# A change to a kernel

A Trainium2 kernel in raw Bass. Each change is traced through the code before it is run; then its result is given, and at the end why.

## The inputs

From the reference program:

~~~python
D_MODEL = 1024
BATCH = 1
SEQ = 512
DEPTH = 2
N_MEM = 256
EPS = 1e-6
ROPE_THETA = 10000.0
QB = 128
NSA_HEADS = 8
NSA_KV = 2
NSA_HPG = NSA_HEADS // NSA_KV
HEAD_DIM = 64
CMP_LEN = 32
CMP_STRIDE = 16
SLC_LEN = 64
SLC_TOPN = 8
WINDOW = 256
FORCE_BONUS = 1000.0
GLA_HEADS = 4
GLA_DK = 64
GLA_DV = 128
GLA_RANK = 16
GLA_TAU = 16.0
GLA_CHUNK = 64
SG_CHUNK = 128
SG_GROUPS = 8
SG_WIDTH = 2 * D_MODEL
SG_GW = SG_WIDTH // SG_GROUPS
X_HEADS = 4
X_HD = D_MODEL // X_HEADS
N_EXPERTS = 16
N_GROUPS = 4
EPG = N_EXPERTS // N_GROUPS
TOP_K = 2
D_EXPERT = 384
N_EVEN = (DEPTH + 1) // 2
N_ODD = DEPTH // 2
NSA_QW = NSA_HEADS * HEAD_DIM
NSA_KVW = NSA_KV * HEAD_DIM
GLA_QKW = GLA_HEADS * GLA_DK
GLA_VW = GLA_HEADS * GLA_DV
HYB_SIZES = (NSA_QW, NSA_KVW, NSA_KVW, NSA_KVW, NSA_KVW, NSA_KVW, NSA_KVW, 3 * NSA_HEADS,
             GLA_QKW, GLA_QKW, GLA_VW, GLA_RANK, GLA_VW)
HYB_IN = sum(HYB_SIZES)
HYB_SPLITS = tuple(int(s) for s in np.cumsum(HYB_SIZES)[:-1])
~~~

The reference program's inputs, by name, type and shape:

~~~text
x: float32 [1, 512, 1024]
mem: float32 [1, 256, 1024]
positions: int32 [1, 512]
norm_mix: float32 [2, 1024]
norm_xattn: float32 [2, 1024]
norm_mem: float32 [2, 1024]
norm_ffn: float32 [2, 1024]
hyb_w_in: float32 [1, 1024, 2856]
hyb_w_out: float32 [1, 1024, 1024]
nsa_qnorm: float32 [1, 64]
nsa_knorm: float32 [1, 3, 64]
nsa_cmp_pe: float32 [1, 2, 32, 64]
nsa_cmp_w1: float32 [1, 2, 2048, 64]
nsa_cmp_w2: float32 [1, 2, 64, 64]
nsa_gate_b: float32 [1, 24]
gla_wa2: float32 [1, 16, 256]
gla_ba: float32 [1, 256]
gla_onorm: float32 [1, 128]
sg_w_in: float32 [1, 1024, 4096]
sg_ln_g: float32 [1, 2048]
sg_ln_b: float32 [1, 2048]
sg_ws: float32 [1, 8, 128, 128]
sg_bs: float32 [1, 8, 128]
sg_w_out: float32 [1, 2048, 1024]
x_wq: float32 [2, 1024, 1024]
x_wkv: float32 [2, 1024, 2048]
x_wo: float32 [2, 1024, 1024]
x_qnorm: float32 [2, 256]
x_knorm: float32 [2, 256]
router_w: float32 [1024, 16]
router_b: float32 [16]
moe_w_in: float32 [2, 16, 1024, 768]
moe_w_out: float32 [2, 16, 384, 1024]
~~~

## The kernel

This version passes the check below. Parts that the changes do not touch are left out, as marked.

~~~python
from contextlib import ExitStack
import numpy as np
import concourse.bass as bass
from concourse import mybir
F32 = mybir.dt.float32
F32R = mybir.dt.float32r
I32 = mybir.dt.int32
ACT = mybir.ActivationFunctionType
ALU = mybir.AluOpType
AX = mybir.AxisListType
P = 128
D = 1024
S = 512
T = S // P
KD = D // P
DEPTH = 2
N_MEM = 256
MT = N_MEM // P
# ... lines 19 to 22 left out
HEADS, KVH, HD = 8, 2, 64
HPG = HEADS // KVH
CMP_LEN, CMP_STRIDE = 32, 16
N_CMP = (S - CMP_LEN) // CMP_STRIDE + 1
# ... lines 27 to 29 left out
GH, GDK, GDV, GRANK, GTAU, GCH = 4, 64, 128, 16, 16.0, 64
# ... lines 31 to 35 left out
XH, XHD = 4, 256
# ... lines 37 to 52 left out
class Core:
    def __init__(self, nc, ctx, a):
        self.nc, self.ctx, self.a = nc, ctx, a
        self.turn, self.taken = 0, 0
        self.banks = [[self.sem(f"phase{b}_{i}") for i in range(PHASE_SEMS)] for b in range(2)]
        sb, sem = self.sb, self.sem
        self.x = sb(ctx, "x_res", [P, T, D])
        self.ident = sb(ctx, "ident", [P, P])
# ... lines 61 to 63 left out
        self.psum = [ctx.enter_context(nc.psum_tensor(f"bank{b}", [P, GC], F32)) for b in range(8)]
# ... lines 65 to 72 left out
    def sb(self, ctx, name, shape, dt=F32):
        return ctx.enter_context(self.nc.sbuf_tensor(name, shape, dt))
    def split_pair(self, ctx, name, k=KD, n=S):
        return (self.sb(ctx, f"{name}_hi", [P, k, n], F32R), self.sb(ctx, f"{name}_lo", [P, k, n], F32R))
    def clear_outputs(self, sp, zeros):
        for b in range(2 * S // P, SLOTS // P):
            sp.dma_start(self.y_dram[b * P:(b + 1) * P, :], zeros).then_inc(self.cleared, 16)
        sp.wait_ge(self.cleared, 16 * (SLOTS // P - 2 * S // P))
    def sem(self, name):
        return self.ctx.enter_context(self.nc.semaphore(name))
    def phase(self):
        self.turn += 1
        self.taken = 0
        if self.turn > 1:
            last = self.banks[self.turn % 2]
            self.nc.gpsimd.sem_clear(range(last[0].num, last[-1].num + 1))
    def psem(self, name):
        s = self.banks[(self.turn + 1) % 2][self.taken]
        self.taken += 1
        return s
# ... lines 93 to 97 left out
    def load(self, sp, upto):
        while self.asked < min(upto, len(self.groups)):
            n = self.asked
            srcs, cols = self.groups[n]
            for h in range(2):
                if n:
                    sp.wait_ge(self.lo_done[h], n)
                sp.dma_start(self.stage[h][:, :, :cols], srcs[h]).then_inc(self.landed[h], 16)
            self.asked += 1
# ... lines 107 to 126 left out
    def split_next_hi(self, act):
        if self.n_hi < self.asked:
            self.split_hi(act, self.n_hi)
    def split_next_lo(self, dve):
        if self.n_lo < self.asked:
            self.split_lo(dve, self.n_lo)
    def product(self, pe, n, feature_major, banks, hi, lo, tiles=T, first=True, last=True, k0=0):
        cols = self.groups[n][1]
        for h in range(2):
            pe.wait_ge(self.lo_done[h], n + 1)
            for b in range(cols // P if feature_major else tiles):
                for kk in range(KH):
                    k = k0 + KH * h + kk
                    for term, (x_part, w_part) in enumerate(((hi, self.w_hi[h]), (hi, self.w_lo[h]), (lo, self.w_hi[h]))):
                        start = first and h == 0 and kk == 0 and term == 0
                        stop = last and h == 1 and kk == KH - 1 and term == 2
                        if feature_major:
                            ins = pe.matmul(banks[b][:, :tiles * P], w_part[:, kk, b * P:(b + 1) * P],
                                            x_part[:, k, :tiles * P], start=start, stop=stop)
                        else:
                            ins = pe.matmul(banks[b][:, :cols], x_part[:, k, b * P:(b + 1) * P],
                                            w_part[:, kk, :cols], start=start, stop=stop)
            ins.then_inc(self.used[h], 1)
    def done(self, engine, n):
        engine.wait_ge(self.used[1], n + 1)
# ... lines 152 to 168 stand in the diff
            pool.memset(m.causal[:, :], 0.0).then_inc(made, 1)
            pool.memset(m.beyond[:, :], 0.0).then_inc(made, 1)
            pool.wait_ge(made, 3)
            pool.affine_select(out=m.ident[:, :], in_=m.ident[:, :], compare_op=ALU.not_equal, fill=1.0,
                               base=0, pattern=[[-1, P]], channel_multiplier=1).then_inc(made, 1)
            pool.affine_select(out=m.causal[:, :], in_=m.causal[:, :], compare_op=ALU.is_ge, fill=NEG,
                               base=0, pattern=[[-1, P]], channel_multiplier=1).then_inc(made, 1)
# ... lines 176 to 184 stand in the diff
        junk = m.sb(c, f"{name}_sq", [P, 2, D])
        ms = m.sb(c, f"{name}_ms", [P, tiles])
        root = m.sb(c, f"{name}_root", [P, tiles])
        rstd = m.sb(c, f"{name}_rstd", [P, tiles])
        gain_in, squared, mean, rooted, normed, turned, hi_out, lo_out, dve_c, stored = (
            m.psem(f"{name}_{s}") for s in ("gain_in", "squared", "mean", "rooted", "normed", "turned",
                                           "hi_out", "lo_out", "dve", "stored"))
        gb = m.sb(c, f"{name}_gain_row", [P, D]) if plain is not None else None
# ... lines 193 to 198 stand in the diff
                else:
                    sp.dma_start(gb[:, :], gain.partition_broadcast(P)).then_inc(gain_in, 16)
                    for t in range(tiles):
                        sp.wait_ge(normed, t + 1)
                        sp.dma_start(h_dram[t * P:(t + 1) * P, :], xn[:, t, :]).then_inc(stored, 16)
                    sp.wait_ge(stored, 16 * tiles)
            @block.scalar
            def _(act):
                def take_root(t):
# ... lines 208 to 213 stand in the diff
                        take_root(t - 1)
                take_root(tiles - 1)
                if plain is None:
                    m.split_next_hi(act)
                if plain is None:
                    act.wait_ge(gain_in, 16)
                for k in range(KD):
                    act.wait_ge(turned, k + 1)
                    if plain is None:
                        act.activation(hi[:, k, :tiles * P], m.psum[k][:, :tiles * P], ACT.Copy,
                                       scale=g[:, k:k + 1]).then_inc(hi_out, 1)
                    elif k % 2 == 0:
                        act.activation(plain[:, k, :tiles * P], m.psum[k][:, :tiles * P], ACT.Copy).then_inc(hi_out, 1)
            @block.vector
# ... lines 228 to 233 stand in the diff
                        dve.tensor_scalar(xn[:, t, :], src[:, t, :], rstd[:, t:t + 1], None, ALU.mult).then_inc(normed, 1)
                    else:
                        if t == 0:
                            dve.wait_ge(gain_in, 16)
                        dve.scalar_tensor_tensor(out=xn[:, t, :], in0=src[:, t, :], scalar=rstd[:, t:t + 1],
                                                 in1=gb[:, :], op0=ALU.mult, op1=ALU.mult).then_inc(normed, 1)
                for t in range(tiles):
                    dve.wait_ge(squared, t + 1)
                    dve.tensor_scalar(ms[:, t:t + 1], ms[:, t:t + 1], 1.0 / D, EPS, ALU.mult, ALU.add).then_inc(mean, 1)
# ... lines 243 to 254 left out
                else:
                    for k in range(1, KD, 2):
                        dve.wait_ge(turned, k + 1)
                        dve.tensor_copy(plain[:, k, :tiles * P], m.psum[k][:, :tiles * P]).then_inc(lo_out, 1)
            @block.tensor
            def _(pe):
                for t in range(tiles):
                    pe.wait_ge(normed, t + 1)
                    for k in range(KD):
                        ins = pe.transpose(m.psum[k][:, t * P:(t + 1) * P], xn[:, t, k * P:(k + 1) * P], m.ident[:, :])
                        if t == tiles - 1:
                            ins.then_inc(turned, 1)
def store_x(m, out):
    m.phase()
    stored = m.psem("x_stored")
    with m.nc.Block() as block:
        @block.sync
        def _(sp):
            for t in range(T):
                sp.dma_start(out[0, t * P:(t + 1) * P, :], m.x[:, t, :]).then_inc(stored, 16)
            sp.wait_ge(stored, 16 * T)
# ... lines 276 to 285 left out
def hybrid_projection(m, outputs, first, hi, lo):
# ... lines 287 to 289 left out
    out_act, out_dve = m.psem("proj_out_act"), m.psem("proj_out_dve")
# ... lines 291 to 293 left out
    with nc.Block() as block:
        @block.sync
        def _(sp):
            m.load(sp, first + len(kinds) + 1)
        @block.tensor
        def _(pe):
            for j, (fm, _) in enumerate(kinds):
                if j >= 2:
                    pe.wait_ge(out_act, sum(k[1] // 2 for k in kinds[:j - 1]))
                    pe.wait_ge(out_dve, sum(k[1] // 2 for k in kinds[:j - 1]))
                m.product(pe, first + j, fm, [bank(j, b) for b in range(4)], hi, lo)
        def read_out(engine, copy, j, b):
# ... lines 306 to 309 left out
            elif j == 1:
                parts = ps[:, :].rearrange("p (w kv c) -> p w kv c", w=2, kv=2)
                copy(qk[:, b, HEADS:, :].rearrange("p (w g) d -> p w (g d)", w=2), parts[:, :, 0, :])
                copy(v_sw[:, b, :, :], parts[:, :, 1, :]).then_inc(engine, 1)
# ... lines 314 to 347 left out
def nsa_prepare(m, c, qk, kvc):
# ... lines 349 to 361 left out
    with ExitStack() as t:
# ... lines 363 to 405 left out
        with nc.Block() as block:
# ... lines 407 to 433 left out
            def _(pool):
                pool.memset(w1[:, :, :, :], 0.0).then_inc(zeroed, 1)
                pool.memset(w2[:, :, :], 0.0).then_inc(zeroed, 1)
                pool.memset(vbd[:, :, :, :], 0.0).then_inc(zeroed, 1)
                pool.memset(kcT[:, :], 0.0).then_inc(zeroed, 1)
            @block.vector
            def _(dve):
# ... lines 441 to 459 left out
                for kv in range(2):
                    if kv:
                        dve.wait_ge(hidden, 1)
                    for lh in range(2):
                        src = kvc[:, kv, lh * 16:lh * 16 + 16 * N_CMP].rearrange("p (c l) -> p l c", l=16)
# ... lines 465 to 549 left out
        (gb_in, masks, gated, g_lin, dve_c, subbed, exped, normed, turned, kept, out_ps) = (
            m.psem(f"cmp_{s}") for s in ("gb_in", "masks", "gated", "g_lin", "dve", "subbed",
                                         "exped", "normed", "turned", "kept", "out_ps"))
# ... lines 553 to 555 left out
            def _(sp):
                sp.dma_start(gate_b[:, :], a["nsa_gate_b"][0].partition_broadcast(P)).then_inc(gb_in, 16)
            @block.gpsimd
            def _(pool):
                pool.memset(cmask[:, :, :], 0.0).then_inc(masks, 1)
                pool.memset(cone[:, :, :], 1.0).then_inc(masks, 1)
                pool.wait_ge(masks, 2)
                for tile_, fill in ((cmask, NEG), (cone, 0.0)):
                    pool.affine_select(out=tile_[:, :, :], in_=tile_[:, :, :], compare_op=ALU.is_ge, fill=fill,
                                       base=-(CMP_LEN - 1), pattern=[[P, T], [-CMP_STRIDE, CP]],
                                       channel_multiplier=1).then_inc(masks, 1)
# ... lines 567 to 589 left out
            def _(act):
                act.wait_ge(subbed, 1)
                act.activation(cp[:, :, :, :, :], cs[:, :, :, :, :], ACT.Exp).then_inc(exped, 1)
                act.wait_ge(g_lin, 1)
                act.activation(gate[:, :, :, :].rearrange("p t h b -> p (t h b)"),
                               ga[:, :, :].rearrange("p t c -> p (t c)"), ACT.Sigmoid).then_inc(gated, 1)
                for g in range(KVH):
                    act.wait_ge(turned, g + 1)
                    act.activation(cpT[:, g], m.psum[6 + g][:, :].rearrange("p (i t) -> p i t", i=T), ACT.Copy).then_inc(kept, 1)
# ... lines 599 to 636 left out
def nsa_attention(m, qkT, kcT, vbd, v_sw, ga, mix):
    nc = m.nc
    units = [(i, br, h) for i in range(T) for br in range(2) for h in range(HPG)]
    NU = len(units)
# ... lines 641 to 643 left out
    with ExitStack() as t:
# ... lines 645 to 647 left out
        prob = m.sb(t, "prob", [P, 2, 2, S])
        probT = m.sb(t, "probT", [P, 2, S])
        nmax = m.sb(t, "nmax", [P, 2, 2])
        sums = m.sb(t, "sums", [P, 2, KVH, HPG])
# ... lines 652 to 654 left out
        (zeroed, dve_c, maxed, exped, turned, kept_act, kept_dve, summed, scaled, combined) = (
            m.psem(f"attn_{s}") for s in ("zeroed", "dve", "maxed", "exped", "turned", "kept_act",
                                          "kept_dve", "summed", "scaled", "combined"))
        scored = [m.psem(f"attn_scored{g}") for g in range(KVH)]
        with nc.Block() as block:
            @block.sync
            def _(sp):
                sp.wait_ge(zeroed, 1)
                m.clear_outputs(sp, zeros[:, :])
            @block.tensor
            def _(pe):
                def score(u):
                    i, br, h = units[u]
                    kt = keys(u)
                    for g in range(KVH):
                        half = slice(g * HD, (g + 1) * HD)
                        ins = pe.matmul(m.psum[2 * (u % 2) + g][:, 0:len(kt) * P], qkT[half, h, i * P:(i + 1) * P],
                                        qkT[half, 4 + br, kt[0] * P:(kt[-1] + 1) * P], start=True, stop=True)
                        ins.then_inc(scored[g], 1)
# ... lines 674 to 697 left out
            def _(act):
                def exp(u):
# ... lines 700 to 706 left out
                    for e in range(2):
                        act.activation(prob[:, u % 2, e, 0:w], m.psum[2 * (u % 2) + e][:, 0:w], ACT.Exp,
                                       bias=nmax[:, u % 2, e:e + 1],
                                       accum_out=sums[:, br, e, h:h + 1]).then_inc(exped, 1)
# ... lines 711 to 718 left out
            def _(dve):
                link = Chain(dve, dve_c).link
                def maximum(u):
# ... lines 722 to 765 left out
def gla(m, gqk, gv, gr, al, mix):
# ... lines 767 to 770 left out
    with ExitStack() as t:
# ... lines 772 to 774 left out
        keep = m.sb(t, "keep", [P, GCH])
# ... lines 776 to 798 left out
        def read_scores(dve, f):
            for h in (2 * f, 2 * f + 1):
                for p in range(2):
                    half = slice(p * GCH, (p + 1) * GCH)
                    src = m.psum[h % 2][half, :].rearrange("p (i c) -> p i c", i=T)[:, :, p * GCH:(p + 1) * GCH]
# ... lines 804 to 808 left out
        with nc.Block() as block:
            @block.sync
            def _(sp):
                sp.dma_start(wa[0:GRANK, :], a["gla_wa2"][0]).then_inc(small_in, 16)
                sp.dma_start(wa[GRANK:GRANK + 1, :], a["gla_ba"]).then_inc(small_in, 16)
                sp.dma_start(og[:, :], a["gla_onorm"][0].partition_broadcast(P)).then_inc(small_in, 16)
# ... lines 815 to 894 left out
            def _(act):
# ... lines 896 to 907 left out
                for f in range(NF):
                    act.wait_ge(d_ks, f + 1)
                    act.activation(ks[:, :, :], ks[:, :, :], ACT.Exp).then_inc(e_ks, 1)
# ... lines 911 to 916 left out
                for i in range(T):
                    act.wait_ge(o_done, i + 1)
                    act.activation(o[:, i, :], m.psum[4 + i][:, :], ACT.Copy).then_inc(o_k, 1)
# ... lines 920 to 922 left out
            def _(dve):
# ... lines 924 to 933 left out
                dve.wait_ge(exped, 1)
# ... lines 935 to 1001 left out
def split_transpose(m, name, src, hi, lo):
    m.phase()
    turned, hi_out, lo_out = (m.psem(f"{name}_{s}") for s in ("turned", "hi_out", "lo_out"))
    with m.nc.Block() as block:
        @block.tensor
        def _(pe):
            for k in range(KD):
                for t in range(T):
                    ins = pe.transpose(m.psum[k][:, t * P:(t + 1) * P], src[:, t, k * P:(k + 1) * P], m.ident[:, :])
                ins.then_inc(turned, 1)
        @block.scalar
        def _(act):
            m.split_next_hi(act)
            for k in range(KD):
                act.wait_ge(turned, k + 1)
                act.activation(hi[:, k, :], m.psum[k][:, :], ACT.Copy).then_inc(hi_out, 1)
        @block.vector
        def _(dve):
            m.split_next_lo(dve)
            for k in range(KD):
                dve.wait_ge(hi_out, k + 1)
                dve.tensor_tensor(lo[:, k, :], m.psum[k][:, :], hi[:, k, :], ALU.subtract).then_inc(lo_out, 1)
def linear_residual(m, name, first, n_cols, parts):
    m.phase()
    added = m.psem(f"{name}_added")
# ... lines 1027 to 1033 left out
    with m.nc.Block() as block:
        @block.sync
        def _(sp):
            m.load(sp, first + total + 1)
        @block.scalar
        def _(act):
            for j in range(total):
                m.split_hi(act, first + j)
        @block.tensor
        def _(pe):
            for n in range(n_cols):
                if n >= 2:
                    pe.wait_ge(added, T * (n - 1))
                for q, (hi, lo) in enumerate(parts):
                    m.product(pe, first + n * len(parts) + q, False, m.psum[4 * (n % 2):4 * (n % 2) + 4], hi, lo,
                              first=q == 0, last=q == len(parts) - 1)
        @block.vector
        def _(dve):
            for j in range(total):
                m.split_lo(dve, first + j)
                done = j - 1
# ... lines 1055 to 1061 stand in the diff
        with ExitStack() as c2:
# ... lines 1063 to 1082 stand in the diff
def project_heads(m, name, first, n_groups, normed, tiles, hi, lo, out, ms):
    m.phase()
    nc = m.nc
    out_act, out_dve = m.psem(f"{name}_out_act"), m.psem(f"{name}_out_dve")
    hpg = GC // XHD
    n_normed = normed // GC
    with ExitStack() as t:
        junk = m.sb(t, f"{name}_junk", [P, GC])
        with nc.Block() as block:
            @block.sync
            def _(sp):
                m.load(sp, first + n_groups + 1)
            @block.tensor
            def _(pe):
                for n in range(n_groups):
                    if n >= 2:
                        pe.wait_ge(out_act, tiles * min(n - 1, n_normed))
                        if n - 1 > n_normed:
                            pe.wait_ge(out_dve, tiles * (n - 1))
                        else:
                            pe.wait_ge(out_dve, tiles * (n - 1))
                    m.product(pe, first + n, False, m.psum[4 * (n % 2):4 * (n % 2) + 4], hi, lo, tiles=tiles)
            @block.scalar
            def _(act):
                m.split_hi(act, first)
                for n in range(n_groups):
# ... lines 1109 to 1113 left out
                    for i in range(tiles):
                        for h in range(hpg):
                            ins = act.activation(junk[:, h * XHD:(h + 1) * XHD],
                                                 m.psum[4 * (n % 2) + i][:, h * XHD:(h + 1) * XHD], ACT.Square,
                                                 accum_out=ms[:, i, n * hpg + h:n * hpg + h + 1])
                        ins.then_inc(out_act, 1)
                        act.wait_ge(out_act, n * tiles + i + 1)
            @block.vector
            def _(dve):
                m.split_lo(dve, first)
                for n in range(n_groups):
# ... lines 1125 to 1127 left out
                    for i in range(tiles):
                        if n < n_normed:
                            dve.wait_ge(out_act, n * tiles + i + 1)
                        dve.tensor_copy(out[:, i, n * GC:(n + 1) * GC], m.psum[4 * (n % 2) + i][:, :]).then_inc(out_dve, 1)
def norm_heads(m, name, src, tiles, gain, scale, ms, dst):
    m.phase()
    nc = m.nc
    g_in, mean, rooted, normed, turned, out_act, out_dve, dve_c = (
        m.psem(f"{name}_{s}") for s in ("g_in", "mean", "rooted", "normed", "turned", "out_act", "out_dve", "dve"))
    with ExitStack() as t:
        g = m.sb(t, f"{name}_g", [P, XHD])
        root = m.sb(t, f"{name}_root", [P, tiles * XH])
        with nc.Block() as block:
            @block.sync
            def _(sp):
                sp.dma_start(g[:, :], gain.partition_broadcast(P)).then_inc(g_in, 16)
            @block.scalar
            def _(act):
                act.wait_ge(mean, 1)
                act.activation(root[:, :], ms[:, :, :].rearrange("p t h -> p (t h)"), ACT.Sqrt).then_inc(rooted, 1)
                for k in range(0, KD, 2):
                    act.wait_ge(turned, k + 1)
                    act.activation(dst[:, k, :], m.psum[k][:, 0:tiles * P], ACT.Copy).then_inc(out_act, 1)
            @block.vector
            def _(dve):
                link = Chain(dve, dve_c).link
                dve.tensor_scalar(ms[:, :, :], ms[:, :, :], 1.0 / XHD, EPS, ALU.mult, ALU.add).then_inc(mean, 1)
# ... lines 1155 to 1158 left out
                for i in range(tiles):
# ... lines 1160 to 1163 left out
                    ins.then_inc(normed, 1)
                for k in range(1, KD, 2):
                    dve.wait_ge(turned, k + 1)
                    dve.tensor_copy(dst[:, k, :], m.psum[k][:, 0:tiles * P]).then_inc(out_dve, 1)
            @block.tensor
            def _(pe):
                pe.wait_ge(normed, tiles)
                for k in range(KD):
                    for i in range(tiles):
                        ins = pe.transpose(m.psum[k][:, i * P:(i + 1) * P], src[:, i, k * P:(k + 1) * P], m.ident[:, :])
                    ins.then_inc(turned, 1)
def cross_attend(m, name, qT, kT, v, o_hi, o_lo):
    m.phase()
# ... lines 1177 to 1186 stand in the diff
        with nc.Block() as block:
            @block.tensor
# ... lines 1189 to 1266 stand in the diff
    with ExitStack() as c:
        kT = m.sb(c, f"{nm}_kT", [P, KD, N_MEM])
        v = m.sb(c, f"{nm}_kv", [P, MT, 2 * D])
# ... lines 1270 to 1285 stand in the diff
        with ExitStack() as c2:
            q = m.sb(c2, f"{nm}_q", [P, T, D])
            ms = m.sb(c2, f"{nm}_qms", [P, T, XH])
            hi, lo = m.split_pair(c2, f"{nm}_h")
            norm_transpose(m, f"{nm}_nx", m.x, a["norm_xattn"][layer], T, hi, lo)
            project_heads(m, f"{nm}_q", first + 4, 2, D, T, hi, lo, q, ms)
            norm_heads(m, f"{nm}_qn", q, T, a["x_qnorm"][layer], XHD ** -0.5, ms, qT)
        o_hi, o_lo = m.split_pair(c, f"{nm}_o")
        cross_attend(m, f"{nm}_at", qT, kT, v[:, :, D:2 * D], o_hi, o_lo)
        linear_residual(m, f"{nm}_wo", first + 6, 2, [(o_hi, o_lo)])
def sgu_layer(m, layer, first):
# ... lines 1297 to 1299 left out
    with ExitStack() as c:
# ... lines 1301 to 1304 left out
        with ExitStack() as c2:
            hi, lo = m.split_pair(c2, "h_sg")
# ... lines 1307 to 1314 left out
            (read, small_in, ws_in, ws_masked, mean, squared, varied, rooted, dve_c, centred, gained, turned) = (
                m.psem(f"sg_{s}") for s in ("read", "small_in", "ws_in", "ws_masked", "mean", "squared", "varied",
                                           "rooted", "dve", "centred", "gained", "turned"))
            with nc.Block() as block:
                @block.sync
                def _(sp):
                    sp.dma_start(ws[:, :, :], a["sg_ws"][0].rearrange("g t s -> t g s")).then_inc(ws_in, 16)
                    m.load(sp, first + NGR)
                    sp.dma_start(g[:, :], a["sg_ln_g"][0].partition_broadcast(P)).then_inc(small_in, 16)
                    sp.dma_start(b[:, :], a["sg_ln_b"][0].partition_broadcast(P)).then_inc(small_in, 16)
                    sp.dma_start(bsr[:, :, :], a["sg_bs"][0].partition_broadcast(P)).then_inc(small_in, 16)
                    m.load(sp, first + 2 * NGR + 1)
                    sp.wait_ge(small_in, 48)
                @block.gpsimd
                def _(pool):
                    pool.wait_ge(ws_in, 16)
                    pool.affine_select(out=ws[:, :, :], in_=ws[:, :, :], compare_op=ALU.is_ge, fill=0.0, base=0,
                                       pattern=[[0, SGG], [-1, P]], channel_multiplier=1).then_inc(ws_masked, 1)
                    pool.wait_ge(small_in, 48)
                    for i in range(T):
                        pool.wait_ge(centred, i + 1)
                        pool.tensor_tensor(v[:, i, :], v[:, i, :], g[:, :], ALU.mult).then_inc(gained, 1)
                @block.tensor
                def _(pe):
# ... lines 1339 to 1344 left out
                    for q in range(2):
                        for j in range(4):
                            ins = pe.transpose(m.psum[q][:, j * P:(j + 1) * P], ws[:, 4 * q + j, :], m.ident[:, :])
                        ins.then_inc(turned, 1)
                @block.scalar
                def _(act):
                    m.split_hi(act, first)
                    for n in range(2 * NGR):
                        m.split_hi(act, first + n + 1)
                        if n == NGR:
                            act.wait_ge(mean, 1)
                            for i in range(T):
                                if i:
                                    act.wait_ge(squared, i)
                                act.activation(junk[:, :], v[:, i, :], ACT.Square, bias=nmean[:, i:i + 1],
                                               accum_out=var[:, i:i + 1]).then_inc(squared, 1)
# ... lines 1361 to 1363 left out
                        for t in range(4):
                            ps = m.psum[4 * (n % 2) + t][:, :]
                            if n < NGR:
                                act.activation(v[:, t, n * GC:(n + 1) * GC], ps, ACT.Gelu_apprx_tanh,
                                               accum_out=vsum[:, t, n:n + 1]).then_inc(read, 1)
                            else:
                                act.activation(uT[:, 4 * (n - NGR) + t, :], ps, ACT.Gelu_apprx_tanh).then_inc(read, 1)
                    for q in range(2):
                        act.wait_ge(turned, q + 1)
# ... lines 1373 to 1400 left out
        mixed, biased, gated, split, lo_out = (m.psem(f"sg_{s}") for s in ("mixed", "biased", "gated", "split", "lo_out"))
        with nc.Block() as block:
            @block.tensor
            def _(pe):
                for k in range(KU):
                    if k >= 8:
                        pe.wait_ge(biased, k - 7)
                    for i in range(T):
                        ins = pe.matmul(m.psum[k % 8][:, i * P:(i + 1) * P], v[:, i, k * P:(k + 1) * P],
                                        wsT[:, k * SGG // KU, :], start=True, stop=True)
                    ins.then_inc(mixed, 1)
            @block.vector
            def _(dve):
                for k in range(KU):
                    dve.wait_ge(mixed, k + 1)
                    dve.tensor_tensor(m.psum[k % 8][:, :].rearrange("p (i t) -> p i t", i=T),
                                      m.psum[k % 8][:, :].rearrange("p (i t) -> p i t", i=T),
                                      bsr[:, k * SGG // KU, :].unsqueeze(1).to_broadcast([P, T, P]), ALU.add).then_inc(split, 1)
                    dve.wait_ge(split, k + 1)
                    dve.tensor_tensor(uT[:, k, :], uT[:, k, :], m.psum[k % 8][:, :], ALU.mult).then_inc(biased, 1)
            @block.scalar
            def _(act):
                for k in range(KU):
                    act.wait_ge(biased, k + 1)
                    act.activation(um_hi[:, k, :], uT[:, k, :], ACT.Copy).then_inc(gated, 1)
            @block.gpsimd
            def _(pool):
                for k in range(KU):
                    pool.wait_ge(gated, k + 1)
                    pool.tensor_tensor(um_lo[:, k, :], uT[:, k, :], um_hi[:, k, :], ALU.subtract).then_inc(lo_out, 1)
                pool.wait_ge(lo_out, KU)
# ... lines 1432 to 1434 left out
    nc, a, nm = m.nc, m.a, f"r{layer}"
# ... lines 1436 to 1441 left out
        ones, before = tile("ones", [P, P]), tile("before", [P, P])
# ... lines 1443 to 1458 left out
        be, ebf = tile("be", [P, NB, NE]), tile("ebf", [P, NB + 1])
        (ins_in, made, dve_c, logits, maxed, exped, counted, counts, zeroed, slots_at) = (m.psem(f"{nm}_{s}") for s in (
            "ins_in", "made", "dve", "logits", "maxed", "exped", "counted", "counts", "zeroed", "slots_at"))
# ... lines 1462 to 1464 left out
            def _(sp):
                sp.dma_start(rw[:, :, :], a["router_w"].rearrange("(k p) e -> p k e", p=P)).then_inc(ins_in, 16)
                sp.dma_start(rb[:, :], a["router_b"].partition_broadcast(P)).then_inc(ins_in, 16)
                sp.wait_ge(made, 1)
                with nc.allow_non_contiguous_dma(reason="a small table of slots"):
                    sp.dma_start(idx_dram.rearrange("(b p) o -> p (b o)", p=P), zeros_i[:, :]).then_inc(zeroed, 16)
                sp.wait_ge(zeroed, 16)
# ... lines 1472 to 1512 left out
            def _(act):
                act.wait_ge(maxed, 1)
                act.activation(pr[:, :, :], lg[:, :, :], ACT.Exp).then_inc(exped, 1)
# ... lines 1516 to 1580 left out
def moe_experts(m, layer, meta, h_dram, idx_dram, y_dram):
    m.phase()
    nc, a, nm = m.nc, m.a, f"e{layer}"
# ... lines 1584 to 1588 left out
    gate_ps, up_ps, turn_ps, act_ps, y_ps = m.psum[0], m.psum[1], m.psum[2:4], m.psum[4], m.psum[5:7]
    with ExitStack() as t:
        wi = [m.sb(t, f"{nm}_wi{q}", [P, KC, 2 * DE]) for q in range(CI)]
        wi_hi, wi_lo = ([m.sb(t, f"{nm}_wi_{s}{q}", [P, KC, 2 * DE], F32R) for q in range(CI)] for s in ("hi", "lo"))
# ... lines 1593 to 1609 left out
        with nc.Block() as block:
# ... lines 1611 to 1679 left out
            def _(act):
# ... lines 1681 to 1685 left out
                def split_in(b, q):
                    act.wait_ge(wi_in[q], b * 16 + 16)
                    act.activation(wi_hi[q][:, :, :], wi[q][:, :, :], ACT.Copy).then_inc(wi_his[q], 1)
                def run_block(b, more):
# ... lines 1690 to 1697 left out
                    act.activation(auT[:, :, :], act_ps[:, 0:DE].rearrange("p (f t) -> p f t", f=CO), ACT.Copy).then_inc(aT_out, 1)
# ... lines 1699 to 1702 left out
                    act.activation(y[:, 0:GC], y_ps[0][:, :], ACT.Copy).then_inc(y_act, 1)
# ... lines 1704 to 1718 left out
            def _(dve):
# ... lines 1720 to 1728 left out
                def run_block(b, more):
# ... lines 1730 to 1740 left out
                    dve.tensor_copy(y[:, GC:D], y_ps[1][:, :]).then_inc(y_dve, 1)
# ... lines 1742 to 1749 left out
def moe_combine(m, layer, slot_i, wgt, y_dram):
    m.phase()
    nc = m.nc
    with ExitStack() as t:
        yg = m.sb(t, f"c{layer}_y", [P, 2 * T, D])
        got = [m.sem(f"c{layer}_got{j}") for j in range(2 * T)]
        added = m.psem(f"c{layer}_added")
# ... lines 1757 to 1759 left out
            def _(pool):
                for j in order:
                    pool.indirect_dma_start(out=yg[:, j, :], out_offset=None, in_=y_dram,
                                            in_offset=bass.IndirectOffsetOnAxis(ap=slot_i[:, j:j + 1], axis=0)).then_inc(got[j], 16)
            @block.vector
            def _(dve):
                for n, j in enumerate(order):
                    dve.wait_ge(got[j], 16)
                    if n:
                        dve.wait_ge(added, n)
                    dve.scalar_tensor_tensor(out=m.x[:, j % T, :], in0=yg[:, j, :], scalar=wgt[:, j:j + 1],
                                             in1=m.x[:, j % T, :], op0=ALU.mult, op1=ALU.add).then_inc(added, 1)
def moe(m, layer):
    nm = f"moe{layer}"
    h_dram = m.nc.dram_tensor(f"{nm}_h", [S, D], F32).ap()
# ... lines 1775 to 1786 left out
def build_trunk(nc, a, out, parts="all"):
    with ExitStack() as ctx:
# ... lines 1789 to 1796 left out
        if parts in ("all", "hyb"):
            add("hyb", a["hyb_w_in"][0], [(O_QA, O_KC), (O_KS, O_GA), (O_KC, O_KS), (O_QB, O_VB), (O_VB, O_AL),
                                          (O_R, O_END), (O_GA, O_QB), (O_AL, O_R)])
            add("hyb_out", a["hyb_w_out"][0], two)
        for layer in range(DEPTH):
            if layer == 1 and parts in ("all", "sgu"):
                add("sgu", a["sg_w_in"][0], eight[4:] + eight[:4])
                add("sgu_out", a["sg_w_out"][0], two)
            if parts == "all" or parts == f"x{layer}":
                add(f"x{layer}", a["x_wkv"][layer], four)
# ... lines 1807 to 1823 stand in the diff
            elif layer == 1 and "sgu" in at:
                sgu_layer(m, layer, at["sgu"])
            if f"x{layer}" in at:
                cross_attention(m, layer, at[f"x{layer}"])
            if parts == "all" or parts == f"moe{layer}":
                moe(m, layer)
        store_x(m, out)
_INS = ["x", "mem", "positions", "norm_mix", "norm_xattn", "norm_mem", "norm_ffn", "hyb_w_in", "hyb_w_out",
# ... lines 1832 to 1850 left out
~~~

## The check

Each version is built for the chip and then run in the instruction-level simulator with its race detector on. The run must end, and the outputs must be finite and agree with the reference within bounds. A version can fail by a data race, a semaphore race, a deadlock, NaN or inf, wrong values, a read of memory that it has not written, or a refusal by the build. The simulator fills memory that was never written with NaN and refuses most reads of bytes that still belong to an earlier tile.

## Change 1, to the kernel above

~~~diff
--- before.py
+++ after.py
@@ -152,17 +152,10 @@
 def setup(m):
     m.phase()
     nc, ctx = m.nc, m.ctx
-    loaded = m.x_loaded = m.psem("x_loaded")
     made = m.psem("consts_made")
     m.causal = m.sb(ctx, "causal_neg", [P, P])
     m.beyond = m.sb(ctx, "beyond_neg", [P, P])
     with nc.Block() as block:
-        @block.sync
-        def _(sp):
-            for t in range(T):
-                sp.dma_start(m.x[:, t, :], m.a["x"][0, t * P:(t + 1) * P, :]).then_inc(loaded, 16)
-            m.load(sp, 1)
-            sp.wait_ge(loaded, 16 * T)
         @block.gpsimd
         def _(pool):
             pool.memset(m.ident[:, :], 0.0).then_inc(made, 1)
@@ -176,9 +169,10 @@
             pool.affine_select(out=m.beyond[:, :], in_=m.beyond[:, :], compare_op=ALU.is_gt, fill=NEG,
                                base=0, pattern=[[1, P]], channel_multiplier=-1).then_inc(made, 1)
             pool.wait_ge(made, 6)
-def norm_transpose(m, name, src, gain, tiles, hi, lo, plain=None, h_dram=None):
+def norm_transpose(m, name, src, gain, tiles, hi, lo, plain=None, h_dram=None, source=None):
     m.phase()
     nc = m.nc
+    loaded = m.psem(f"{name}_loaded")
     with ExitStack() as c:
         xn = m.sb(c, f"{name}_xn", [P, tiles, D])
         g = m.sb(c, f"{name}_gain", [P, KD])
@@ -193,6 +187,10 @@
         with nc.Block() as block:
             @block.sync
             def _(sp):
+                if source is not None:
+                    for t in range(tiles):
+                        sp.dma_start(src[:, t, :], source[t * P:(t + 1) * P, :]).then_inc(loaded, 16)
+                    m.load(sp, 1)
                 if plain is None:
                     with nc.allow_non_contiguous_dma(reason="one gain per partition"):
                         sp.dma_start(g[:, :], gain.rearrange("(k p) -> p k", p=P)).then_inc(gain_in, 16)
@@ -208,6 +206,8 @@
                     act.wait_ge(mean, t + 1)
                     act.activation(root[:, t:t + 1], ms[:, t:t + 1], ACT.Sqrt).then_inc(rooted, 1)
                 for t in range(tiles):
+                    if source is not None:
+                        act.wait_ge(loaded, 16 * (t + 1))
                     act.activation(junk[:, t % 2], src[:, t, :], ACT.Square, accum_out=ms[:, t:t + 1])\
                        .then_inc(squared, 1)
                     if t:
@@ -228,6 +228,8 @@
             def _(dve):
                 link = Chain(dve, dve_c).link
                 def normalize(t):
+                    if source is not None:
+                        dve.wait_ge(loaded, 16 * (t + 1))
                     dve.wait_ge(rooted, t + 1)
                     link(dve.reciprocal(rstd[:, t:t + 1], root[:, t:t + 1]))
                     if plain is None:
@@ -1055,7 +1057,7 @@
                 if done >= 0 and done % len(parts) == len(parts) - 1:
                     add(dve, done)
             add(dve, total - 1)
-def hybrid_layer(m, first, mix_out=None):
+def hybrid_layer(m, first):
     a = m.a
     with ExitStack() as c:
         mix = m.sb(c, "mix", [P, T, D])
@@ -1063,20 +1065,12 @@
             outputs = qk, v_sw, kvc, gqk, gv, gr, ga, al = projection_outputs(m, c2)
             with ExitStack() as c3:
                 hi, lo = m.split_pair(c3, "h_mix0")
-                norm_transpose(m, "mix0", m.x, a["norm_mix"][0], T, hi, lo)
+                norm_transpose(m, "mix0", m.x, a["norm_mix"][0], T, hi, lo, source=a["x"][0])
                 hybrid_projection(m, outputs, first, hi, lo)
             with ExitStack() as c3:
                 qkT, kcT, vbd = nsa_prepare(m, c3, qk, kvc)
                 nsa_attention(m, qkT, kcT, vbd, v_sw, ga, mix)
             gla(m, gqk, gv, gr, al, mix)
-        if mix_out is not None:
-            m.phase(); s = m.psem("mixdbg")
-            with m.nc.Block() as block:
-                @block.sync
-                def _(sp):
-                    for t in range(T):
-                        sp.dma_start(mix_out[t * P:(t + 1) * P, :], mix[:, t, :]).then_inc(s, 16)
-                    sp.wait_ge(s, 64)
         hi, lo = m.split_pair(c, "mixT")
         split_transpose(m, "mix0o", mix, hi, lo)
         linear_residual(m, "hyb_out", first + 8, 2, [(hi, lo)])
@@ -1177,10 +1171,13 @@
     nc = m.nc
     HH = XHD // P
     units = [(h, i) for h in range(XH) for i in range(T)]
+    NU = len(units)
+    RING, AHEAD = 4, 3
+    score_ps, turn_ps, out_ps = m.psum[0:4], m.psum[4:6], m.psum[6:8]
     (scored, maxed, exped, normed, turned, kept, summed, o_hi_out, o_lo_out, dve_c) = (m.psem(f"{name}_{s}") for s in (
         "scored", "maxed", "exped", "normed", "turned", "kept", "summed", "o_hi_out", "o_lo_out", "dve"))
     with ExitStack() as t:
-        prob = m.sb(t, f"{name}_prob", [P, 2, N_MEM])
+        prob = m.sb(t, f"{name}_prob", [P, RING, N_MEM])
         pT = m.sb(t, f"{name}_pT", [P, 2, MT, S])
         nmax = m.sb(t, f"{name}_nmax", [P, len(units)])
         sums = m.sb(t, f"{name}_sums", [P, len(units)])
@@ -1189,78 +1186,82 @@
             def _(pe):
                 def score(u):
                     h, i = units[u]
-                    if u >= 2:
-                        pe.wait_ge(exped, u - 1)
+                    if u >= RING:
+                        pe.wait_ge(exped, u - RING + 1)
                     for d in range(HH):
-                        ins = pe.matmul(m.psum[u % 2][:, 0:N_MEM], qT[:, HH * h + d, i * P:(i + 1) * P], kT[:, HH * h + d, :],
-                                        start=d == 0, stop=d == HH - 1)
+                        ins = pe.matmul(score_ps[u % RING][:, 0:N_MEM], qT[:, HH * h + d, i * P:(i + 1) * P],
+                                        kT[:, HH * h + d, :], start=d == 0, stop=d == HH - 1)
                     ins.then_inc(scored, 1)
-                score(0)
+                for u in range(AHEAD):
+                    score(u)
                 for u, (h, i) in enumerate(units):
-                    if u + 1 < len(units):
-                        score(u + 1)
                     pe.wait_ge(normed, u + 1)
                     if u >= 2:
                         pe.wait_ge(kept, u - 1)
                     for j in range(MT):
-                        ins = pe.transpose(m.psum[2 + u % 2][:, j * P:(j + 1) * P], prob[:, u % 2, j * P:(j + 1) * P], m.ident[:, :])
+                        ins = pe.transpose(turn_ps[u % 2][:, j * P:(j + 1) * P], prob[:, u % RING, j * P:(j + 1) * P], m.ident[:, :])
                     ins.then_inc(turned, 1)
+                    if u + AHEAD < NU:
+                        score(u + AHEAD)
                     if i == T - 1:
                         pe.wait_ge(kept, u + 1)
-                        if h >= 2:
-                            pe.wait_ge(o_lo_out, HH * (h - 1))
                         for d in range(HH):
+                            if h:
+                                pe.wait_ge(o_lo_out, HH * (h - 1) + d + 1)
                             for j in range(MT):
-                                ins = pe.matmul(m.psum[4 + 2 * (h % 2) + d][:, :], v[:, j, h * XHD + d * P:h * XHD + (d + 1) * P],
+                                ins = pe.matmul(out_ps[d][:, :], v[:, j, h * XHD + d * P:h * XHD + (d + 1) * P],
                                                 pT[:, h % 2, j, :], start=j == 0, stop=j == MT - 1)
                             ins.then_inc(summed, 1)
             @block.scalar
             def _(act):
-                def keep(u):
-                    h, i = units[u]
+                def exp(u):
+                    act.wait_ge(maxed, u + 1)
+                    if u >= RING:
+                        act.wait_ge(turned, u - RING + 1)
+                    act.activation(prob[:, u % RING, :], score_ps[u % RING][:, 0:N_MEM], ACT.Exp, bias=nmax[:, u:u + 1],
+                                   accum_out=sums[:, u:u + 1]).then_inc(exped, 1)
+                def output(h):
+                    for d in range(HH):
+                        act.wait_ge(summed, HH * h + d + 1)
+                        act.activation(o_hi[:, HH * h + d, :], out_ps[d][:, :], ACT.Copy).then_inc(o_hi_out, 1)
+                for u in range(AHEAD - 1):
+                    exp(u)
+                for u, (h, i) in enumerate(units):
+                    if u + AHEAD - 1 < NU:
+                        exp(u + AHEAD - 1)
                     act.wait_ge(turned, u + 1)
                     if h >= 2 and i == 0:
                         act.wait_ge(summed, HH * (h - 1))
                     act.activation(pT[:, h % 2, :, i * P:(i + 1) * P],
-                                   m.psum[2 + u % 2][:, 0:MT * P].rearrange("p (j t) -> p j t", j=MT), ACT.Copy).then_inc(kept, 1)
-                def output(h):
-                    for d in range(HH):
-                        act.wait_ge(summed, HH * h + d + 1)
-                        act.activation(o_hi[:, HH * h + d, :], m.psum[4 + 2 * (h % 2) + d][:, :], ACT.Copy).then_inc(o_hi_out, 1)
-                m.split_next_hi(act)
-                for u, (h, i) in enumerate(units):
-                    act.wait_ge(maxed, u + 1)
-                    if u >= 2:
-                        act.wait_ge(turned, u - 1)
-                    act.activation(prob[:, u % 2, :], m.psum[u % 2][:, 0:N_MEM], ACT.Exp, bias=nmax[:, u:u + 1],
-                                   accum_out=sums[:, u:u + 1]).then_inc(exped, 1)
-                    if u:
-                        keep(u - 1)
-                    if h and i == 1:
+                                   turn_ps[u % 2][:, 0:MT * P].rearrange("p (j t) -> p j t", j=MT), ACT.Copy).then_inc(kept, 1)
+                    if h and i == 0:
                         output(h - 1)
-                keep(len(units) - 1)
+                    if u == T + 1:
+                        m.split_next_hi(act)
                 output(XH - 1)
             @block.vector
             def _(dve):
                 link = Chain(dve, dve_c).link
                 def maximum(u):
                     dve.wait_ge(scored, u + 1)
-                    dve.tensor_reduce(nmax[:, u:u + 1], m.psum[u % 2][:, 0:N_MEM], AX.X, ALU.max, negate=True).then_inc(maxed, 1)
+                    dve.tensor_reduce(nmax[:, u:u + 1], score_ps[u % RING][:, 0:N_MEM], AX.X, ALU.max, negate=True).then_inc(maxed, 1)
                 def rest(h):
                     for d in range(HH):
                         dve.wait_ge(o_hi_out, HH * h + d + 1)
-                        dve.tensor_tensor(o_lo[:, HH * h + d, :], m.psum[4 + 2 * (h % 2) + d][:, :], o_hi[:, HH * h + d, :],
+                        dve.tensor_tensor(o_lo[:, HH * h + d, :], out_ps[d][:, :], o_hi[:, HH * h + d, :],
                                           ALU.subtract).then_inc(o_lo_out, 1)
-                maximum(0)
-                m.split_next_lo(dve)
+                for u in range(AHEAD):
+                    maximum(u)
                 for u, (h, i) in enumerate(units):
-                    if u + 1 < len(units):
-                        maximum(u + 1)
                     dve.wait_ge(exped, u + 1)
                     link(dve.reciprocal(sums[:, u:u + 1], sums[:, u:u + 1]))
-                    dve.tensor_scalar(prob[:, u % 2, :], prob[:, u % 2, :], sums[:, u:u + 1], None, ALU.mult).then_inc(normed, 1)
-                    if h and i == 2:
+                    dve.tensor_scalar(prob[:, u % RING, :], prob[:, u % RING, :], sums[:, u:u + 1], None, ALU.mult).then_inc(normed, 1)
+                    if u + AHEAD < NU:
+                        maximum(u + AHEAD)
+                    if h and i == 1:
                         rest(h - 1)
+                    if u == T + 3:
+                        m.split_next_lo(dve)
                 rest(XH - 1)
 def cross_attention(m, layer, first):
     a, nm = m.a, f"x{layer}"
@@ -1270,16 +1271,8 @@
         with ExitStack() as c2:
             mem = m.sb(c2, f"{nm}_mem", [P, MT, D])
             ms = m.sb(c2, f"{nm}_kms", [P, MT, XH])
-            m.phase()
-            loaded = m.psem(f"{nm}_mem_in")
-            with m.nc.Block() as block:
-                @block.sync
-                def _(sp):
-                    for i in range(MT):
-                        sp.dma_start(mem[:, i, :], a["mem"][0, i * P:(i + 1) * P, :]).then_inc(loaded, 16)
-                    sp.wait_ge(loaded, 16 * MT)
             hi, lo = m.split_pair(c2, f"{nm}_mem", n=N_MEM)
-            norm_transpose(m, f"{nm}_nm", mem, a["norm_mem"][layer], MT, hi, lo)
+            norm_transpose(m, f"{nm}_nm", mem, a["norm_mem"][layer], MT, hi, lo, source=a["mem"][0])
             project_heads(m, f"{nm}_kv", first, 4, D, MT, hi, lo, v, ms)
             norm_heads(m, f"{nm}_kn", v, MT, a["x_knorm"][layer], 1.0, ms, kT)
         qT = m.sb(c, f"{nm}_qT", [P, KD, S])
@@ -1807,17 +1800,6 @@
                 add(f"xq{layer}", a["x_wq"][layer], two)
                 add(f"xo{layer}", a["x_wo"][layer], two)
         setup(m)
-        if parts not in ("all", "hyb"):
-            m.phase()
-            z = m.sb(ctx, "ztest", [P, D]); zs = m.psem("ztest")
-            with nc.Block() as block:
-                @block.gpsimd
-                def _(pool):
-                    pool.memset(z[:, :], 0.0).then_inc(zs, 1)
-                @block.sync
-                def _(sp):
-                    sp.wait_ge(zs, 1)
-                    m.clear_outputs(sp, z[:, :])
         for layer in range(DEPTH):
             if layer == 0 and "hyb" in at:
                 hybrid_layer(m, at["hyb"])
~~~

### Trace

1. Hunks in order.
- `setup` loses the four DMAs into `m.x`, `m.load(sp, 1)` and `sp.wait_ge(loaded, 16 * T)`. `m.x_loaded` disappears.
- `norm_transpose` gains `source` and a phase semaphore `loaded`. SP issues `tiles` DMAs into `src` and then `m.load(sp, 1)`. ACT and DVE wait `16 * (t + 1)`.
- `hybrid_layer` loses the `mix_out` block and passes `source=a["x"][0]`.
- `cross_attend` gets a four-slot ring for scores (banks 0-3) and `prob`, transposes in banks 4-5, outputs in banks 6-7, new waits, and moved weight splits.
- `cross_attention` drops the load phase for `mem` and passes `source=a["mem"][0]`.
- `build_trunk` drops a zeroing phase that runs only for partial builds.

2. Removed setup block. Who writes `m.x` before its first read? In a full build, `hybrid_layer` is the first user, and its `norm_transpose` issues `src[:, t, :] <- source[t*P:(t+1)*P, :]`. Both sides are [128, 1024] F32 and SP issues them, so this is a plain copy. Whether an unseen line uses `m.x_loaded` cannot be told. The printed layer code does not name it. Later phases read `m.x` after a block whose ACT waits reach 64, the full total of the four DMAs.

3. Weight load order. `split_next_hi` tests `self.n_hi < self.asked` while the program is being written. Is `asked` already 1 at that point? The sync body stands before the scalar body, and `m.load(sp, 1)` is in it, so group 0 is requested before ACT's split is written. For `mem`, `asked` is already above 1 and the loop emits nothing.

4. Semaphore supply. `norm_transpose` now takes 11: `loaded` plus the ten named ones. The `sg_` phase takes 12 from the same banks, so the supply holds.

5. The new waits on `loaded`. SP runs:
`sp.dma_start(src[:, t, :], source[...]).then_inc(loaded, 16)` for t = 0, 1, 2, 3, with no wait between them. All four can be in flight, and all add to one semaphore.
ACT's first trip does `act.wait_ge(loaded, 16)` and then reads `src[:, 0, :]` in the Square. Which increments can make 16? The Trainium skill's DMA page says that each participating SDMA engine posts its own +1 when its data lands, and that the engines finish independently. With 128 partitions, k = 16. If 15 engines have finished tile 0 and one of them has also finished its share of tile 1, the count is 15 + 1 = 16. The last engine's eight partitions of tile 0 are then still unwritten.
The middle trip waits for 32, and shares of tiles 2 and 3 can fill that too. Only the last, 64, is the total and is unambiguous.

6. Could something else order these? SP's queue order is issue order only, and the same page states that completion is not FIFO per issuing engine. It describes this exact case, a wait for `16·(k+1)` on a semaphore shared by DMAs in flight, as passable too early. Nothing on ACT precedes the Square except that wait. DVE's `dve.wait_ge(loaded, 16 * (t + 1))` has the same form, and `rooted` adds only an order behind ACT's early read.

7. Comparison with the other DMA waits in print. The removed code waited for `16 * T`, and `cleared`, `stored` and `small_in` (48) are also waited for at their totals. `stage` loads are spaced by `lo_done`, and `moe_combine` gives each gather its own `got[j]`. The new partial counts have neither protection. The `mem` call repeats the fault with two DMAs: a wait for 16 while up to 32 increments are in flight.

8. `cross_attend`, deadlock question. PE issues scores 0-2 and DVE takes maxima 0-2. ACT does exp(0), exp(1), then exp(2) inside u = 0. DVE normalizes 0, PE transposes 0 and issues score(3), and DVE takes maximum(3).
At u = 1, score(4) waits `exped` >= 1, already met. At ACT's u = 2, exp(4) waits `turned` >= 1 and `maxed` >= 5. Maximum(4) follows DVE's normalization of 1, which needs only exp(1). The chain moves.

9. First head end, u = 3. PE transposes 3, issues score(6) (`exped` >= 3), then waits `kept` >= 4. ACT's keep(3) stands behind exp(5), whose score was issued at PE's u = 2. It closes. Output(0) follows at ACT u = 4 and rest(0) at DVE u = 5. At u = 7 PE waits `o_lo_out` >= 1, then 2, and rest(0) gives both.
At the last head, u = 15, the waits are 5 and 6. Rest(2) at DVE u = 13 supplies them after output(2) at ACT u = 12. Score, exp and maximum stop at 15 through `u + AHEAD < NU` and `u + AHEAD - 1 < NU`. No cycle.

10. Reuse in `cross_attend`. Score bank u % 4 is rewritten after `exped` u - 3, which itself follows `maxed` of that unit. Prob slot u % 4 is rewritten after `turned` u - 3, so the transpose has read it. Turn bank u % 2 waits `kept` u - 1. Output bank d waits the subtraction of the previous head in the same d, which waited `o_hi_out`, so both readers are finished. `pT[:, h % 2]` at h = 2 waits `summed` >= 2, the two matmul groups of head 0.

11. Moved splits and growth. ACT splits at u = 5 and DVE at u = 7, in that order, once each. The split bodies are left out, but PE runs no `product` here, so their waits meet nothing later in this phase. `prob` grows by 2 * 256 * 4 = 2 KiB per partition; the total cannot be formed. The zeroing phase removed from `build_trunk` was skipped under "all", so a full build loses nothing there.

12. Weighing. The attention ring holds in every trip traced. The fault met first is in phase `mix0`: `act.wait_ge(loaded, 16)` can be satisfied by increments of different DMAs. It exists in the program whatever the timing, so a detector that follows increments should report it as a semaphore race before any value is compared. The remaining doubt is whether the simulator treats such DMAs as completing in order. The forecast is a semaphore race on `mix0_loaded`.

Verdict before the run: it fails with a semaphore race (chance of passing: 12 in 100).

### Result

The version failed with a semaphore race.

~~~text
SemaphoreRace: Activation (I-92) waits for semaphore $148 phase1_0 >= 16, which can be met by SP (I-82) (incremented it to 16) and also by SP (I-85) (incremented it to 64): on hardware the wait may pass after either.
~~~

## Trying a fix

Step 5 found this fault. In the message, phase1_0 ($148) is `loaded` in phase `mix0`; Activation I-92 waits for its first 16, and SP I-82 and I-85 are the DMAs of t = 0 and t = 3. Each tile needs its own semaphore, for `mem` too.

~~~diff
--- before.py
+++ after.py
@@ -173,5 +173,5 @@
     m.phase()
     nc = m.nc
-    loaded = m.psem(f"{name}_loaded")
+    loaded = [m.sem(f"{name}_loaded{t}") for t in range(tiles)] if source is not None else []
     with ExitStack() as c:
         xn = m.sb(c, f"{name}_xn", [P, tiles, D])
@@ -190,5 +190,5 @@
                 if source is not None:
                     for t in range(tiles):
-                        sp.dma_start(src[:, t, :], source[t * P:(t + 1) * P, :]).then_inc(loaded, 16)
+                        sp.dma_start(src[:, t, :], source[t * P:(t + 1) * P, :]).then_inc(loaded[t], 16)
                     m.load(sp, 1)
                 if plain is None:
@@ -208,5 +208,5 @@
                 for t in range(tiles):
                     if source is not None:
-                        act.wait_ge(loaded, 16 * (t + 1))
+                        act.wait_ge(loaded[t], 16)
                     act.activation(junk[:, t % 2], src[:, t, :], ACT.Square, accum_out=ms[:, t:t + 1])\
                        .then_inc(squared, 1)
@@ -230,5 +230,5 @@
                 def normalize(t):
                     if source is not None:
-                        dve.wait_ge(loaded, 16 * (t + 1))
+                        dve.wait_ge(loaded[t], 16)
                     dve.wait_ge(rooted, t + 1)
                     link(dve.reciprocal(rstd[:, t:t + 1], root[:, t:t + 1]))
~~~

Every wait now asks for the whole total of one DMA on a semaphore that nothing else increments, so no other tile's share can meet it, and loading stays tile by tile. The eight semaphores, four for `mix0` and two per `mem` call, are permanent like `got[j]`; the kernel's total count is not printed, so exhaustion is the main risk. A fault in the rewritten `cross_attend`, hidden until now, is the smaller one. Chance of passing: 82 in 100.

The patched version passed the check.

The run confirms that the race is gone, that the build had room for the eight added semaphores, and that the check finds no fault in the rewritten `cross_attend` behind it; the patched version was not run on a chip. The patch cures the fault in both uses of `source` and keeps the tile-by-tile start. It gives up eight semaphores for the whole kernel. The check reports no other such wait; `act.wait_ge(wi_in[q], b * 16 + 16)` also takes partial counts, but the loads that raise `wi_in[q]` stand in left-out lines.

## Why change 1 failed

A count shared by DMAs in flight proves a transfer landed only at the full total; this follows from the Trainium skill's DMA page, where each engine posts its own completion. Before the change `sp.wait_ge(loaded, 16 * T)`, and `16 * MT` for `mem`, held the block open until that total. By the same page a chip could read stale or unloaded rows in the Square; not run on a chip.

The trace in hindsight. Step 5 decided it, with step 6 ruling out any other order. Recounted: 4 × 16 = 64 as the only unambiguous total; 1 + 10 = 11 phase semaphores; score(4) waiting `exped` >= 1; PE at u = 15 waiting `o_lo_out` >= 5 and 6; `prob` growth 2 × 256 × 4 = 2 KiB.

The result settles step 12's doubt: the checker does not take these DMAs as completing in order. Step 2's doubt about unseen uses of `m.x_loaded` and step 11's unformed space total are settled by the patched version, which passes with `m.x_loaded` gone and the larger `prob`. Step 11 rested on left-out split bodies. Step 5 speaks of one middle trip, but with T = 4 there are two: the third waits for 48, which shares of tile 3 can help to fill.

To carry over. When a change replaces one wait for the total of several DMAs by waits for partial counts, check what orders the DMAs that each wait does not count. A partial count is sound where each of those DMAs is ordered after the wait, or after the completions that the wait counts. Otherwise wait for the full total, or give each transfer in flight its own semaphore.
